# A change to a kernel

A Trainium2 kernel in raw Bass. Each change is traced through the code before it is run; then its result is given, and at the end why.

## The inputs

From the reference program:

~~~python
D_MODEL = 1024
BATCH = 1
SEQ = 512
DEPTH = 1
CHUNK = 64
MAX_STREAM_CHUNKS = 64
POOL_WINDOWS = (2, 4, 8, 16)
POOL_GROUPS = len(POOL_WINDOWS)
D_POOL = D_MODEL // 2
POOL_GW = D_POOL // POOL_GROUPS
D_CONV = D_MODEL // 2
CONV_WIDTH = 31
N_HEADS = 8
QK_NOPE = 64
QK_ROPE = 32
V_HEAD = 64
Q_LORA = 384
KV_LORA = 256
ROPE_THETA = 10000.0
Q_BLOCK = 128
N_BRANCH = 3
OFF_CONV = D_POOL
OFF_Q = OFF_CONV + 2 * D_CONV
OFF_KV = OFF_Q + Q_LORA
OFF_KR = OFF_KV + KV_LORA
OFF_GATE = OFF_KR + QK_ROPE
D_IN = OFF_GATE + N_BRANCH * D_MODEL
IN_SPLITS = (OFF_CONV, OFF_Q, OFF_KV, OFF_KR, OFF_GATE)
N_EXPERTS = 16
N_GROUPS = 4
EXPERTS_PER_GROUP = N_EXPERTS // N_GROUPS
TOPK_GROUPS = 1
TOP_K = 2
D_EXPERT = 512
MOE_BLOCK = 128
D_PLE = 256
DEEPNORM_ALPHA = (2 * DEPTH) ** 0.25
DEEPNORM_BETA = (8 * DEPTH) ** -0.25
LN_EPS = 1e-5
RMS_EPS = 1e-6
DEPTH_2 = 2
N_EVEN = (DEPTH_2 + 1) // 2
N_ODD = DEPTH_2 // 2
ALPHA = (2 * DEPTH_2) ** 0.25
BETA = (8 * DEPTH_2) ** -0.25
def setup_inputs(seed=0):
    out = dict(first_inputs(seed))
    for name, value in second_inputs(seed + 1).items():
        if name != "x":
            out[name + "_2"] = value
    return out
def setup_inputs(seed=0):
    import zlib
    import numpy as np
    out = dict(_drawn_inputs(seed))
    spreads = {}
    factors = {'conv_ln_b': 3.173,
     'q_norm_g': 5.097,
     'kv_norm_g': 4.255,
     'ssm_conv_b_2': 8.0,
     'ssm_d_2': 3.714,
     'ssm_norm_g_2': 8.0,
     'ffn_conv_b_2': 8.0}
    for name, (base, spread) in spreads.items():
        noise = np.random.default_rng([zlib.crc32(name.encode()), seed]).standard_normal(out[name].shape)
        drawn = base * np.exp(spread * noise) if base else spread * noise
        out[name] = jnp.asarray(drawn.astype(out[name].dtype))
    for name, factor in factors.items():
        out[name] = (out[name] * factor).astype(out[name].dtype)
    return out
~~~

## The kernel

This version passes the check below. Parts that the changes do not touch are left out, as marked.

~~~python
from contextlib import ExitStack
import numpy as np
import concourse.bass as bass
from concourse import mybir
F32 = mybir.dt.float32
I32 = mybir.dt.int32
ALU = mybir.AluOpType
ACT = mybir.ActivationFunctionType
AX = mybir.AxisListType
P = 128
S = 512
D = 1024
C8 = D // P
# ... lines 14 to 78 left out
class Count:
    def __init__(self, sem):
        self.sem, self.n, self.i, self.per = sem, 0, None, 0
    def inc(self, ins):
        ins.then_inc(self.sem, 1)
        self.n += 1
    def now(self, back=0):
        return self.n - back if self.i is None else self.i * self.per + (self.n - self.first * self.per - back)
# ... lines 87 to 95 left out
def build(nc, w_stream, x, p, positions, par, cst, sel16, x_tok, y_slots, out):
    with ExitStack() as ctx:
        def sb(name, cols, dt=F32):
            return ctx.enter_context(nc.sbuf_tensor(name, [P, cols], dt))
        def sem(name):
            return ctx.enter_context(nc.semaphore(name))
        ring = sb("ring", NS * SLAB * P)
        Xt, Rt, SQt = sb("X", C8 * S), sb("R", C8 * S), sb("SQ", C8 * S)
        X, R, SQ = (t[:, :].rearrange("p (c s) -> p c s", s=S) for t in (Xt, Rt, SQt))
# ... lines 105 to 109 left out
        bank = [ctx.enter_context(nc.psum_tensor(f"bank{i}", [P, S], F32)) for i in range(8)]
        slab_full = [sem(f"slab_full{i}") for i in range(NS)]
        slab_used = sem("slab_used")
        e_full, e_used = [sem(f"e_full{i}") for i in range(ES)], sem("e_used")
        e_mfull, e_afull, x_index, pool_waited = (
            sem(n) for n in ("e_mfull", "e_afull", "x_index", "pool_waited"))
        e_mout, e_aout = [sem(f"e_mout{i}") for i in range(4)], [sem(f"e_aout{i}") for i in range(4)]
        m_full, a_full = sem("m_full"), sem("a_full")
        m_out = [sem(f"m_out{i}") for i in range(4)]
        a_out = [sem(f"a_out{i}") for i in range(4)]
        constants_loaded, first_loaded, warm = sem("constants_loaded"), sem("first_loaded"), sem("warm")
        x_loaded = [sem(f"x_loaded{n}") for n in range(len(X_PARTS))]
        loaded, p_loaded, sel_loaded = sem("loaded"), sem("p_loaded"), sem("sel_loaded")
        dve_step, act_step = sem("dve_step"), sem("act_step")
        ln_centred, ln_rstd, ln_scaled = sem("ln_centred"), sem("ln_rstd"), sem("ln_scaled")
# ... lines 125 to 130 stand in the diff
            sem(n) for n in ("att_q", "att_v", "att_masked", "att_max", "att_rs", "att_prob"))
        merged = sem("merged")
        b_full = [sem(f"b_full{n}") for n in range(2)]
        b_prod, b_copy, b_sum, b_out, b_weights, b_inputs = (
            sem(n) for n in ("b_prod", "b_copy", "b_sum", "b_out", "b_weights", "b_inputs"))
        routed, xtok_sent, slots_known, experts_known, slots_split, table_known = (
            sem(n) for n in ("routed", "xtok_sent", "slots_known", "experts_known", "slots_split", "table_known"))
        tok_sum, y_filled, gate_done, r_early, in_gate = (
            sem(n) for n in ("tok_sum", "y_filled", "gate_done", "r_early", "in_gate"))
        half_summed, half_centred, half_squared, half_squares, half_scaled, half_done = (
            sem(n) for n in ("half_summed", "half_centred", "half_squared", "half_squares", "half_scaled", "half_done"))
        xg_loaded, yo_sent = [sem(f"xg_loaded{n}") for n in range(2)], [sem(f"yo_sent{n}") for n in range(2)]
        yg_loaded = [sem(f"yg_loaded{n}") for n in range(2 * NT)]
        sc_in, sc_y, xbc_conv, xbc_done, dt_e, dt_ln, a_neg, dt_ready = (
            sem(n) for n in ("sc_in", "sc_y", "xbc_conv", "xbc_done", "dt_e", "dt_ln", "a_neg", "dt_ready"))
        ssd_dx, ssd_prev, ssd_l, ssd_e, ssd_m, ssd_d, ssd_u, dte = (
            sem(n) for n in ("ssd_dx", "ssd_prev", "ssd_l", "ssd_e", "ssd_m", "ssd_d", "ssd_u", "dte"))
        ffn_conv, ffn_g, ffn_silu = sem("ffn_conv"), sem("ffn_g"), sem("ffn_silu")
        st_prod, st_copy, st_sum, st_out, st_weights, st_inputs = (
            sem(n) for n in ("st_prod", "st_copy", "st_sum", "st_out", "st_weights", "st_inputs"))
        f_e, f_ln, f_cum, f_rows, f_ones, acs_twice = (
            sem(n) for n in ("f_e", "f_ln", "f_cum", "f_rows", "f_ones", "acs_twice"))
        out_done = sem("out_done")
# ... lines 154 to 176 left out
        PLE = ar(_o["PLE"], 2)
# ... lines 178 to 218 left out
        DTB = ar(_s["DT"], 6)
        DT, DTE, ACS, TK = (arena[:, _s[n]:_s[n] + S] for n in ("DTV", "DTE", "ACS", "TK"))
# ... lines 221 to 225 left out
        H = S // 2
# ... lines 227 to 258 left out
        for stage, plain in PLAIN.items():
# ... lines 260 to 267 left out
        def st_at(kind, stage, p, n, i=None):
# ... lines 269 to 277 left out
        FB, F8 = ar(_x["F"], 6), ar(_x["F"] + 3072, 2)
        def head_tile(h):
            return A0["head"] + (h if h < 2 else 3 * (h // 2) - 1 + h % 2)
        def pair_tile(j):
            return A0["head"] + (3 * j + 4 if j < 6 else 17 + j)
        ATT = {
# ... lines 284 to 314 left out
        HALF = (slice(0, H), slice(H, S))
        SUM, SUMSQ = SQ[:, 0], SQ[:, 1]
        def part_of(name, h):
            return (slice(0, 3 * P), slice(3 * P, S))[h] if name == "lnf1" else HALF[h]
        def part_size(name, h):
            return part_of(name, h).stop - part_of(name, h).start
# ... lines 321 to 324 left out
        def r_square(name, m, h):
            return 12 * RNORM[name]["index"] + (m if m < 4 else m + 4 * h) + 1
# ... lines 327 to 335 left out
        def pp_tile(m, h=0):
            return T0["ple"] + (m if m < 4 else 4 + 6 * h + PLE_HALF[h].index((0, m)))
# ... lines 338 to 349 left out
        def a_ready(eng, t, i=None, per=0):
            eng.wait_ge(a_full, lin(i, per, t + 1))
        def m_read(eng, t, i=None, per=0):
            eng.wait_ge(m_out[t % 4], lin(i, per // 4, t // 4 + 1))
        def a_read(eng, t, i=None, per=0):
            eng.wait_ge(a_out[t % 4], lin(i, per // 4, t // 4 + 1))
# ... lines 356 to 367 left out
        def abank(t):
            return bank[4 + t % 4]
        @block.sync
        def _(sp):
# ... lines 372 to 435 left out
            for h in range(2):
                for k in range(C8):
                    sp.wait_ge(*done("lnf1", h, k))
# ... lines 439 to 442 left out
        def _(pe):
# ... lines 444 to 481 left out
            def stats(name, waits=(), between=None):
# ... lines 483 to 503 left out
            def provisional_mean(name):
# ... lines 505 to 510 left out
                pe.matmul(abank(t)[:, :], mean_p, R[:, 0], start=True, stop=True).then_inc(a_full, 1)
# ... lines 512 to 537 left out
            def r_stats(name, h):
# ... lines 539 to 545 left out
                pe.matmul(abank(t)[:, 0:part_size(name, h)], mean_d, R[:, 7, part_of(name, h)], start=False, stop=True).then_inc(a_full, 1)
                pe.wait_ge(r_squared, r_square(name, 7, h))
                pe.matmul(abank(t + 1)[:, 0:part_size(name, h)], mean_d, square_of(7)[:, part_of(name, h)], start=False, stop=True)\
                    .then_inc(a_full, 1)
            def last_tiles(name, rhs, free=None):
                for h in range(2):
                    for m in range(4, C8):
                        if free and h == 0:
                            st_tile_free(pe, free, m - 4)
                        between = (7, lambda: r_stats(name, 0)) if h == 1 and m == 4 else None
# ... lines 556 to 650 left out
            def products_of(stage, norm, between=None):
# ... lines 652 to 713 left out
                def inputs_summed(p, n, first):
                    if down:
                        if p < 3 and n == 1:
                            pe.wait_ge(st_inputs, t0 + GROUPS[p].stop)
                    elif first and stage != "gates":
                        pe.wait_ge(st_inputs, t0 + n)
# ... lines 720 to 1007 left out
            def ple_half(h, between={}):
                n0 = st["n"]
                for j, (gate, m) in enumerate(PLE_HALF[h]):
# ... lines 1011 to 1015 left out
                    chunks = Xr if gate else [PLE[:, k] for k in range(2)]
# ... lines 1017 to 1094 left out
            for g in range(2):
                t = A0["cb"] + g
                a_read(pe, t - 4)
                for c in range(NT):
                    cs = slice(c * P, (c + 1) * P)
# ... lines 1100 to 1123 left out
            for j in range(C8):
# ... lines 1125 to 1134 left out
                for c in range(NT):
                    cs = slice(c * P, (c + 1) * P)
# ... lines 1137 to 1207 left out
        def _(act):
# ... lines 1209 to 1215 left out
            def normalise(name, between=None):
# ... lines 1217 to 1219 left out
                act.activation(STD[:, :], abank(t)[:, :], ACT.Sqrt, bias=cm(n["eps"], 1),
                               scale=1.0 / (n["c"] * P)).then_inc(a_out[t % 4], 1)
                if between:
                    between()
                for k in range(n["c"]):
                    act.wait_ge(ln_scaled, n["scaled"] + k + 1)
                    b = pc(n["b"], k) if n["ln"] else cm("zero", 1)
                    gk = k + (4 if name == "grms1" else 0)
                    act.activation(n["dst"][:, k], n["src"][:, k], n["fn"], bias=b, scale=pc(n["g"], gk))\
                        .then_inc(ln_done, 1)
            def square(name, m, h=0):
                cs = slice(0, S) if m < 4 else part_of(name, h)
                if name in DOWN_OF and 0 < m < 4:
                    act.wait_ge(r_early, 3 * (RNORM[name]["index"] // 3) + m)
                elif m:
                    m_read(act, r_tile(name, m, h))
                else:
                    act.wait_ge(r_centred, RNORM[name]["index"] + 1)
                act.activation(square_of(m)[:, cs], R[:, m, cs], ACT.Square).then_inc(r_squared, 1)
            def deviation(name, h):
# ... lines 1240 to 1249 stand in the diff
            def residual_norm(name, first=0):
                for m in range(first, C8):
                    square(name, m)
# ... lines 1253 to 1260 stand in the diff
            def half_square(name, h):
                n = LN[name]
                for j in range(4):
                    act.wait_ge(half_centred, 8 * n["index"] + 4 * h + j + 1)
                    act.activation(pairs(SQ, j, h), pairs(n["src"], j, h), ACT.Square).then_inc(half_squared, 1)
            def half_deviation(name, h):
                t = A0[f"{name}_{h}"] + 1
                a_ready(act, t)
                act.activation(STD[:, HALF[h]], abank(t)[:, 0:H], ACT.Sqrt, bias=cm("ln_eps", 1))\
                    .then_inc(a_out[t % 4], 1)
            def half_scale_and_shift(name, h):
                n = LN[name]
                act.wait_ge(loaded, 32)
                for k in range(C8):
                    act.wait_ge(half_scaled, 8 * n["index"] + 4 * h + k // 2 + 1)
                    act.activation(X[:, k, HALF[h]], n["src"][:, k, HALF[h]], ACT.Identity, bias=pc(name + "_b", k),
                                   scale=pc(name + "_g", k)).then_inc(half_done, 1)
            def norm_act(name, between=None):
# ... lines 1279 to 1282 left out
            def attention(name, early, later=None):
# ... lines 1284 to 1294 left out
                def transposed(h, n, i=None):
                    t, at, w = transposed_tile(name, h, n), (0, 512, 896)[n], (512, 384, 384)[n]
                    a_ready(act, t, i, 8)
                    act.activation(a["PTS"][h % 2][:, at:at + w], abank(t)[:, 0:w], ACT.Copy).then_inc(a_out[t % 4], 1)
                def output(h, n, i=None):
# ... lines 1300 to 1302 left out
                    act.activation(o, abank(t)[:, 0:H], ACT.Copy).then_inc(a_out[t % 4], 1)
# ... lines 1304 to 1350 left out
            def copies(stage, p, i=None, behind=None):
                a, e, b, c = (st_bank(stage, n)[:, 0:H] for n in range(4))
                act.wait_ge(st_prod, st_at("prod", stage, p, 1, i))
                act.activation(b, a, ACT.Copy).then_inc(st_copy, 1)
# ... lines 1355 to 1357 left out
                act.activation(PROD[stage], e, ACT.Copy).then_inc(st_copy, 1)
# ... lines 1359 to 1363 left out
                act.activation(c, b, ACT.Copy).then_inc(st_copy, 1)
# ... lines 1365 to 1387 left out
            act.activation(UP[:, 3, 16:16 + S], mbank(t)[:, :], ACT.Copy).then_inc(m_out[t % 4], 1)
# ... lines 1389 to 1412 left out
            def split_heads(dst, t, j, scale):
                m_ready(act, t)
                act.activation(dst[0:64, 2 * j], mbank(t)[0:64, :], ACT.Copy, scale=scale).then_inc(act_step, 1)
# ... lines 1416 to 1421 left out
            def latent_values():
                for k in range(4):
                    t = A0["uv"] + k
                    a_ready(act, t)
                    act.activation(ATT["att"]["V"][:, k], abank(t)[:, :], ACT.Copy).then_inc(a_out[t % 4], 1)
            def pooled_chunks():
                for g in range(4):
                    t = A0["poolw"] + g
                    a_ready(act, t)
                    act.activation(ZB[:, g], abank(t)[:, :], ACT.Identity, bias=cm("zero", 1),
                                   scale=pc("pool_scale", g)).then_inc(a_out[t % 4], 1)
# ... lines 1433 to 1449 left out
            def branch_copy(p, q):
# ... lines 1451 to 1453 left out
                if q == 1:
                    if j:
                        act.wait_ge(b_out, 4 * j - 1)
                    act.activation(b, a, ACT.Copy).then_inc(b_copy, 1)
                elif q == 2:
                    if j:
                        act.wait_ge(b_sum, 2 * j)
                    act.activation(BPROD, e, ACT.Copy).then_inc(b_copy, 1)
                else:
                    if j:
                        act.wait_ge(b_out, 4 * j)
                    act.activation(c, b, ACT.Copy).then_inc(b_copy, 1)
# ... lines 1466 to 1485 left out
            def ple_gate(m, h=0):
                t, cs = pg_tile(m, h), HALF[h] if m >= 6 else slice(0, S)
                m_ready(act, t)
                act.activation(PG[:, m, cs], mbank(t)[:, 0:cs.stop - cs.start], ACT.Sigmoid).then_inc(m_out[t % 4], 1)
# ... lines 1490 to 1503 left out
            def finish(b, i=None, last=False):
                t = actt_tile(b)
                ea_ready(act, t, i)
                act.activation(ACTT, abank(t)[:, :], ACT.Copy).then_inc(e_aout[t % 4], 1)
# ... lines 1508 to 1513 left out
                act.activation(YO[:, b % 2, 0:S], ebank(t)[:, :], ACT.Copy).then_inc(e_mout[t % 4], 1)
# ... lines 1515 to 1539 left out
            def log1p_in(b, src_tile, bias):
# ... lines 1541 to 1543 left out
                act.activation(b[0:16, 5], abank(t)[64:80, :], ACT.Copy).then_inc(a_out[t % 4], 1)
            def log1p_exp(b, n):
                act.wait_ge(dt_ln, 2 * n + 1)
                act.activation(b[0:16, 2], b[0:16, 1], ACT.Exp, scale=-1.0).then_inc(dt_e, 1)
# ... lines 1548 to 1550 left out
            def to_ends():
                act.wait_ge(dte, 1)
                for c in range(NT):
                    last = ACS[0:16, (c + 1) * P - 1:(c + 1) * P]
                    ins = act.activation(DTE[0:16, c * P:(c + 1) * P], ACS[0:16, c * P:(c + 1) * P], ACT.Exp,
                                         bias=last, scale=-1.0)
# ... lines 1557 to 1563 left out
            act.activation(stat[0:16, 50:51], pc("a_log", 0, slice(0, 16)), ACT.Exp).then_inc(a_neg, 1)
            for n in range(4):
                act.wait_ge(st_prod, ST["s_in"]["prod"] + n + 1)
                act.activation((IN1, IN2)[n % 2][:, n // 2], st_bank("s_in", n)[:, :], ACT.Copy).then_inc(st_out, 1)
            for q in range(2, 12):
                copies("s_in", q)
                if q == 2:
                    log1p_in(DTB, "dt", "dt_bias")
                if q == 3:
# ... lines 1573 to 1579 stand in the diff
            for q in range(6):
                copies("s_in", 12 + q)
                if q:
# ... lines 1583 to 1597 left out
            a_ready(act, t)
            act.activation(TK[:, 0:192], abank(t)[:, 0:192], ACT.Copy).then_inc(a_out[t % 4], 1)
            for g in range(2):
                t = A0["btok"] + g
                a_ready(act, t)
                act.activation(BT[:, g], abank(t)[:, :], ACT.Copy).then_inc(a_out[t % 4], 1)
            for g in range(2):
                t = A0["cb"] + g
                a_ready(act, t)
                act.activation(CBS[:, g], abank(t)[:, :], ACT.Copy).then_inc(a_out[t % 4], 1)
            for n in range(6):
                t = A0["state"] + n
                a_ready(act, t)
                act.activation(SQ[:, n], abank(t)[:, :], ACT.Copy).then_inc(a_out[t % 4], 1)
# ... lines 1612 to 1628 left out
            def ffn(layer, after):
# ... lines 1630 to 1641 left out
                for n in range(4):
                    act.wait_ge(st_prod, ST[stage]["prod"] + n + 1)
                    act.activation(FP[:, n, 2:2 + S], st_bank(stage, n)[:, :], ACT.Copy).then_inc(st_out, 1)
# ... lines 1645 to 1662 left out
            def heads_of(j, cs, v):
                for h in range(2):
                    ins = act.activation(QK[0:64, 2 * j + h, cs], v[64 * h:64 * h + 64, :], ACT.Copy,
                                         scale=ATT["fatt"]["scale"] if j < C8 else 1.0)
# ... lines 1667 to 1689 left out
            for q in range(NT):
                t = T0["fv"] + q
                m_ready(act, t)
                act.activation(ATT["fatt"]["V"][:, q, 0:S], mbank(t)[:, :], ACT.Copy).then_inc(m_out[t % 4], 1)
            def more_values():
                for q in range(NT):
                    t = A0["fv"] + q
                    a_ready(act, t)
                    act.activation(ATT["fatt"]["V"][:, q, S:2 * S], abank(t)[:, :], ACT.Copy).then_inc(a_out[t % 4], 1)
# ... lines 1699 to 1702 left out
        def _(dve):
            step = Count(dve_step)
            def sync():
                dve.wait_ge(dve_step, step.now())
            def norm_dve(name, between=None):
# ... lines 1708 to 1722 left out
                dve.reciprocal(RSTD[:, :], STD[:, :]).then_inc(ln_rstd, 1)
# ... lines 1724 to 1728 left out
            def attention(name):
# ... lines 1730 to 1742 left out
                def probabilities(h, part, i=None):
# ... lines 1744 to 1746 left out
                    dve.reciprocal(stat[:, 28 + c:30 + c], stat[:, c:c + 2]).then_inc(att_rs, 1)
# ... lines 1748 to 1773 left out
            def sums_of_weights(stage, p, i=None):
                first, each = STAGE_SLABS[stage]
                slab = first + each * p
                def blocks(q, n=1):
                    at = ((slab + q // 2) % NS) * SLAB * P + (q % 2) * S
                    return ring[:, at:at + n * S]
                for n in (slab, slab + 1):
                    dve.wait_ge(slab_full[n % NS], lin(i, 16, 16 * (n // NS + 1)))
                s = SUMS[stage][p % 2]
                step.inc(dve.tensor_tensor(s[:, 0:2], blocks(2, 2).rearrange("p (q n) -> p q n", q=2),
                                           blocks(0).rearrange("p (q n) -> p q n", q=1).to_broadcast([P, 2, S]),
                                           ALU.subtract))
                sync()
                step.inc(dve.tensor_tensor(s[:, 2], s[:, 1], blocks(2), ALU.add))
                sync()
                dve.tensor_tensor(s[:, 3], blocks(1), s[:, 2], ALU.subtract).then_inc(st_weights, 1)
            def sums_of_gates(k, i=None):
# ... lines 1791 to 1801 left out
                dve.tensor_tensor(t(3), x21, t(1), ALU.subtract).then_inc(st_inputs, 1)
# ... lines 1803 to 1815 left out
            def sums_of_inputs(stage, norm):
                t0 = ST[stage]["inputs"]
                lo, hi = XE[:, :, :, 0:H], XE[:, :, :, H:S]
                dve.wait_ge(*done(norm, 1, 6))
                dve.tensor_tensor(TS[:, 0], lo[:, :, 0], hi[:, :, 0], ALU.subtract).then_inc(st_inputs, 1)
                dve.wait_ge(*done(norm, 1, 7))
                dve.wait_ge(st_inputs, t0 + 1)
                dve.tensor_tensor(TS[:, 1], hi[:, :, 1], TS[:, 0], ALU.subtract).then_inc(st_inputs, 1)
                dve.scalar_tensor_tensor(out=TS[:, 2], in0=hi[:, :, 0], scalar=-1.0, in1=hi[:, :, 1],
                                         op0=ALU.mult, op1=ALU.subtract).then_inc(st_inputs, 1)
                dve.wait_ge(st_inputs, t0 + 2)
                dve.tensor_tensor(TS[:, 3], lo[:, :, 1], TS[:, 1], ALU.subtract).then_inc(st_inputs, 1)
            def residual_norm(name, last_gate=None):
                n = RNORM[name]
                index, alpha, t0 = n["index"], n["alpha"], A0[name]
# ... lines 1831 to 1833 left out
                def shift(m):
# ... lines 1835 to 1841 left out
                    else:
                        ins.then_inc(a_out[t0 % 4], 1)
                def add_tile(m, h):
                    cs = full if m < 4 else part_of(name, h)
                    t = r_tile(name, m, h)
                    m_ready(dve, t)
                    sync()
                    dve.tensor_tensor(R[:, m, cs], base(m)[:, cs], mbank(t)[:, 0:cs.stop - cs.start], ALU.add)\
                        .then_inc(m_out[t % 4], 1)
                def add_sum(m, h):
                    cs = full if m < 4 else part_of(name, h)
                    m_read(dve, r_tile(name, m, h))
                    sync()
                    step.inc(dve.tensor_tensor(SUM[:, cs], R[:, 0, cs] if m == 1 else SUM[:, cs], R[:, m, cs], ALU.add))
                def add_square(m, h):
                    cs = full if m < 4 else part_of(name, h)
                    dve.wait_ge(r_squared, r_square(name, m, h))
                    sync()
                    ins = dve.tensor_tensor(SUMSQ[:, cs], SUMSQ[:, cs], square_of(m)[:, cs], ALU.add)
                    if m == 6:
                        ins.then_inc(r_sums, 1)
                    else:
                        step.inc(ins)
                def variance(h):
                    t, cs = t0 + 2 + 2 * h, part_of(name, h)
                    a_ready(dve, t)
                    dve.wait_ge(r_mean2, 2 * index + h + 1)
                    dve.tensor_tensor(STD[:, cs], abank(t)[:, 0:part_size(name, h)], RSTD[:, cs], ALU.subtract).then_inc(r_var, 1)
                    dve.wait_ge(r_var, 2 * index + h + 1)
                    dve.engine_nop().then_inc(a_out[t % 4], 1)
                def centre_chunk(k, h):
                    t, cs = t0 + 1 + 2 * h, part_of(name, h)
                    ins = dve.tensor_tensor(R[:, k, cs], R[:, k, cs], abank(t)[:, 0:part_size(name, h)], ALU.subtract)
# ... lines 1875 to 1881 left out
                def inverse(h):
                    dve.wait_ge(r_std, 2 * index + h + 1)
                    step.inc(dve.reciprocal(RSTD[:, part_of(name, h)], STD[:, part_of(name, h)]))
# ... lines 1885 to 1895 stand in the diff
                    return 3 * (index // 3) + m
                def first_four(stage):
                    for u in range(6):
                        m1, m2 = 2 * (u // 3), 2 * (u // 3) + 1
                        a_, _, b_, c_ = (st_bank(stage, n)[:, 0:H] for n in range(4))
                        def add(m, e, v, first=u % 3 == 0):
                            r = quarters(R[:, m], e)
                            if first:
                                return dve.scalar_tensor_tensor(out=r, in0=quarters(X[:, m], e), scalar=alpha,
                                                                in1=by_quarter(v), op0=ALU.mult, op1=ALU.add)
                            return dve.tensor_tensor(r, r, by_quarter(v), ALU.add)
# ... lines 1907 to 1913 stand in the diff
                        step.inc(add(m2, 1, PROD[stage]))
                        dve.wait_ge(st_prod, st_at("prod", stage, u, 4))
                        add(m1, 0, a_).then_inc(st_out, 1)
# ... lines 1917 to 1922 stand in the diff
                            a_ready(dve, t0)
                            centre_tile(0, r_centred)
# ... lines 1925 to 1927 left out
                            step.inc(dve.tensor_tensor(SUM, R[:, 0], R[:, 1], ALU.add))
# ... lines 1929 to 1940 left out
                    add_square(1, 0)
# ... lines 1942 to 1946 left out
                def four_tiles():
# ... lines 1948 to 1955 left out
                    for m in range(1, 4):
# ... lines 1957 to 1959 left out
                        if m > 1:
                            add_square(m - 1, 0)
# ... lines 1962 to 1965 left out
                for m in range(4, C8):
                    add_tile(m, 0)
                    if m < C8 - 1:
                        if name not in DOWN_OF:
                            shift(m + 1)
                        add_sum(m, 0)
                    if m > 4 or name not in DOWN_OF:
                        add_square(m - 1, 0)
                a_read(dve, t0)
                add_tile(4, 1)
                add_sum(4, 1)
                variance(0)
                centre(0)
                inverse(0)
# ... lines 1980 to 1989 stand in the diff
                if name == "lnf1":
                    centre_chunk(0, 1)
# ... lines 1992 to 2003 stand in the diff
                    inverse(1)
                    scale(1)
            def half_centre(name, h):
                t, v = A0[f"{name}_{h}"], LN[name]["src"]
                a_ready(dve, t)
                for j in range(4):
                    dve.tensor_tensor(pairs(v, j, h), pairs(v, j, h), twice(abank(t)[:, 0:H]), ALU.subtract)\
# ... lines 2011 to 2035 left out
            dve.memset(R[:, 7, 0:H], 0.0).then_inc(warm, 1)
# ... lines 2037 to 2075 left out
            def conv_taps(first, last):
                for n in range(first, last):
# ... lines 2078 to 2084 left out
                    else:
                        dve.wait_ge(dve_step, step.now(1))
# ... lines 2087 to 2183 left out
            def sums_of_branch(p):
# ... lines 2185 to 2194 left out
                dve.tensor_tensor(s[:, 3], blocks(1), s[:, 2], ALU.subtract).then_inc(b_weights, 1)
            def sums_of_branch_inputs(g):
# ... lines 2197 to 2204 left out
                dve.tensor_tensor(t[:, 3], lo[:, :, 1], t[:, 1], ALU.subtract).then_inc(b_inputs, 1)
# ... lines 2206 to 2376 left out
            dve.tensor_tensor(INBLK, BEGUN[:, :, 0:NB], BEGUN[:, :, 1:NB + 1], ALU.subtract).then_inc(slots_split, 1)
# ... lines 2378 to 2428 left out
            block_of_slots(3)
            rounds = rounds_to_run(dve)
            with dve.Fori(0, rounds) as i:
# ... lines 2432 to 2447 stand in the diff
                if n == 0:
                    step.inc(dve.tensor_scalar(MT[:, q], y, w, None, ALU.mult))
# ... lines 2450 to 2456 left out
            def ln2_add(h):
                sync()
                t = A0[f"mout{h}"]
                for j in range(4):
                    a_ready(dve, t + j)
                    dve.tensor_tensor(pairs(R, j, h), pairs(R, j, h),
                                      abank(t + j)[:, :].rearrange("p (k s) -> p k s", s=H), ALU.add)\
                        .then_inc(a_out[(t + j) % 4], 1)
                    if j == 2:
                        a_read(dve, t)
                        a_read(dve, t + 1)
                        step.inc(dve.tensor_tensor(half_sums(h), pairs(R, 0, h), pairs(R, 1, h), ALU.add))
                a_read(dve, t + 2)
                sync()
                dve.tensor_tensor(half_sums(h), half_sums(h), pairs(R, 2, h), ALU.add).then_inc(half_summed, 1)
                a_read(dve, t + 3)
            for m in range(6):
                ple(m)
            token_outputs(0)
            token_output(1, 0)
            ple(6)
            token_output(1, 1)
            ple(7)
            ln2_add(0)
# ... lines 2481 to 2492 stand in the diff
            half_inverse("ln2", 1)
            def log1p_abs(b, src_tile):
                x_, ab = b[0:16, 0], b[0:16, 1]
# ... lines 2496 to 2498 left out
                step.inc(dve.tensor_scalar(ab, x_, -1.0, None, ALU.mult))
                sync()
                dve.tensor_tensor(ab, ab, x_, ALU.max).then_inc(dt_ln, 1)
            def log1p_sum(b, n):
                e, u, o = b[0:16, 2], b[0:16, 3], b[0:16, 5]
                dve.wait_ge(dt_e, 2 * n + 1)
                dve.tensor_scalar(u, e, 1.0, None, ALU.add).then_inc(dt_ln, 1)
                dve.wait_ge(dt_ln, 2 * n + 2)
# ... lines 2507 to 2516 stand in the diff
                step.inc(dve.tensor_tensor(o, o, ln, ALU.add))
                sync()
            def time_steps():
                x_, ab, o = (DTB[0:16, k] for k in (0, 1, 5))
                step.inc(dve.tensor_scalar(x_, x_, 0.0, None, ALU.max))
                sync()
                step.inc(dve.tensor_tensor(DT[0:16, :], x_, o, ALU.add))
# ... lines 2524 to 2529 stand in the diff
                    ins = dve.tensor_tensor_scan(ACS[0:16, cs], ones[0:16, :], ab[:, cs], 0.0, ALU.mult, ALU.add)
                ins.then_inc(dte, 1)
# ... lines 2532 to 2544 left out
            for m in range(8):
                if m == 1:
                    sums_of_weights("s_in", 2)
# ... lines 2548 to 2557 left out
                                                      op0=ALU.mult, op1=ALU.add))
                if m == 2:
                    log1p_abs(DTB, "dt")
# ... lines 2561 to 2570 stand in the diff
            for m in range(4):
                shared_sums("s_in", 8 + m, IN2[:, m % 2, H:S])
                tiles_ready("s_in", 8 + m)
# ... lines 2574 to 2614 left out
            def finish_pair(j):
                t = pair_tile(j)
                a_ready(dve, t)
                dve.scalar_tensor_tensor(out=YY[:, 8 + j], in0=XBC[:, j], scalar=pc("ssm_d", j), in1=abank(t)[:, :],
                                         op0=ALU.mult, op1=ALU.add).then_inc(a_out[t % 4], 1)
                a_read(dve, t)
                dve.tensor_tensor(YY[:, 8 + j], YY[:, 8 + j], ZS[:, j], ALU.mult).then_inc(sc_y, 1)
            for j in range(C8):
                for h in (2 * j, 2 * j + 1):
                    t = head_tile(h)
                    dve.wait_ge(ssd_u, h + 1)
                    for c in range(NT):
                        cs = slice(c * P, (c + 1) * P)
                        if h >= 2 and c == 0:
                            dve.wait_ge(ssd_m, h - 1)
                        dve.scalar_tensor_tensor(out=LB[:, h % 2, cs], in0=abank(t)[:, cs],
                                                 scalar=TK[:, 16 * c + h:16 * c + h + 1], in1=cm("mask_ssd"),
# ... lines 2632 to 2639 stand in the diff
                    dve.tensor_tensor(MB[:, h % 2], LB[:, h % 2], CBS[:, g], ALU.mult).then_inc(ssd_m, 1)
                    f = slice((h % 8) * 64, (h % 8) * 64 + 64)
                    for c in (1, 2):
# ... lines 2643 to 2646 left out
                        dve.wait_ge(ssd_prev, 2 * h + c)
                if j < 4:
                    t = T0["sout"] + j
# ... lines 2650 to 2655 stand in the diff
            for n in range(4):
                m_read(dve, T0["sout"] + n)
            residual_norm("lnm0")
# ... lines 2659 to 2721 left out
            def forgetting():
                x_, ab, o = FB[0:16, 0], FB[0:16, 1], FB[0:16, 5]
# ... lines 2724 to 2727 left out
                for c in range(NT):
                    cs = slice(c * P, (c + 1) * P)
# ... lines 2730 to 2732 left out
                dve.tensor_scalar(F8[0:16, 0], ab, 1.0, None, ALU.mult).then_inc(f_cum, 1)
                dve.tensor_scalar(F8[0:16, 1], ab, -1.0, None, ALU.mult).then_inc(f_cum, 1)
            QK = ar(_x["QH"], 32)
            sums_of_inputs("fqk", "lnf0")
            sums_of_weights("fqk", 2)
            for p in range(2, C8):
                third_sum("fqk", p)
                if p < C8 - 1:
                    sums_of_weights("fqk", p + 1)
                dve.wait_ge(st_prod, st_at("prod", "fqk", p, 5))
                for h in range(2):
                    r = slice(64 * h, 64 * h + 64)
                    ins = dve.tensor_tensor(QK[0:64, 4 * p + 2 + h, HALF[1]], st_bank("fqk", 3)[r, 0:H], PROD["fqk"][r],
                                            ALU.add)
                ins.then_inc(st_sum, 1)
                if p == 2:
                    log1p_abs(FB, "f")
# ... lines 2750 to 2755 stand in the diff
                if p in (2, 3, 6, 7):
                    n = (2, 3, 6, 7).index(p)
                    dve.memset(QK[64:66, 8 * n:8 * n + 8], 1.0).then_inc(f_ones, 1)
            attention("fatt")
            residual_norm("lnm1")
            ffn(1, "lnf1")
        @block.gpsimd
        def _(pool):
# ... lines 2764 to 2840 left out
            for h in range(SSM_H):
                pool.wait_ge(ssd_u, h + 1)
                if h >= 2:
                    a_ready(pool, pair_tile(h // 2 - 1))
# ... lines 2845 to 2852 left out
            pool.wait_ge(f_rows, 32)
            def all_values():
                for q in range(NT):
# ... lines 2856 to 2861 stand in the diff
def _tiles(w, a=0, b=None):
    return _blocks(w, range(a, w.shape[1] if b is None else b, P))
# ... lines 2864 to 3024 left out
~~~

## The check

Each version is built for the chip and then run in the instruction-level simulator with its race detector on. The run must end, and the outputs must be finite and agree with the reference within bounds. A version can fail by a data race, a semaphore race, a deadlock, NaN or inf, wrong values, a read of memory that it has not written, or a refusal by the build. The simulator fills memory that was never written with NaN and refuses most reads of bytes that still belong to an earlier tile. The race detector takes semaphore waits and drains, with what follows from them, as order. Queue order serves between TensorE's matmuls and transposes, except in the row-tile case below; on another engine it does not order a compute instruction's write after an earlier compute instruction's read, whatever the distance. It also counts as data races, when nothing orders them, two engines on one PSUM bank and 32-partition quadrant, reads included; two matmuls from different row tiles of one tiling mode into one bank and quadrant; and two Pool instructions in which different Q7 cores both read or both write the same 16 partitions, the cores being counted from each operand's start partition. A wait on an engine's compute instruction covers its earlier compute instructions. Most reads of SBUF or PSUM bytes last written under another tensor's name are refused, padding included.

## Change 1, to the kernel above

~~~diff
--- before.py
+++ after.py
@@ -125,6 +125,7 @@
         ln_squared, ln_done = sem("ln_squared"), sem("ln_done")
         r_centred, r_squared, r_sums, r_mean2, r_var, r_std, r_scaled, x_done = (
             sem(n) for n in ("r_centred", "r_squared", "r_sums", "r_mean2", "r_var", "r_std", "r_scaled", "x_done"))
+        last_mean, last_centred = (sem(n) for n in ("last_mean", "last_centred"))
         conv_in, pads_zero, pool_mixed, rope_q, k_rope, k_rope_in = (
             sem("conv_in"), sem("pads_zero"), sem("pool_mixed"), sem("rope_q"), sem("k_rope"), sem("k_rope_in"))
         att_q, att_v, att_masked, att_max, att_rs, att_prob = (
@@ -1240,10 +1241,12 @@
                 n, t, cs = 2 * RNORM[name]["index"] + h, A0[name] + 1 + 2 * h, part_of(name, h)
                 a_ready(act, t)
                 act.activation(RSTD[:, cs], abank(t)[:, 0:part_size(name, h)], ACT.Square).then_inc(r_mean2, 1)
+                if name == "lnf1" and h == 1:
+                    act.activation(SUM[:, cs], abank(t)[:, 0:part_size(name, h)], ACT.Copy).then_inc(last_mean, 1)
                 act.wait_ge(r_var, n + 1)
                 act.activation(STD[:, cs], STD[:, cs], ACT.Sqrt, bias=cm("ln_eps", 1)).then_inc(r_std, 1)
-            def scale_and_shift(name, h):
-                for k in range(C8):
+            def scale_and_shift(name, h, chunks=range(C8)):
+                for k in chunks:
                     act.wait_ge(r_scaled, 16 * RNORM[name]["index"] + 8 * h + k + 1)
                     act.activation(X[:, k, part_of(name, h)], R[:, k, part_of(name, h)], ACT.Identity, bias=pc(name + "_b", k),
                                    scale=pc(name + "_g", k)).then_inc(x_done, 1)
@@ -1253,8 +1256,13 @@
                 square(name, 4, 1)
                 deviation(name, 0)
                 square(name, 5, 1)
-                scale_and_shift(name, 0)
-                square(name, 6, 1)
+                if name == "lnf1":
+                    scale_and_shift(name, 0, range(5))
+                    square(name, 6, 1)
+                    scale_and_shift(name, 0, range(5, C8))
+                else:
+                    scale_and_shift(name, 0)
+                    square(name, 6, 1)
                 square(name, 7, 1)
                 deviation(name, 1)
                 scale_and_shift(name, 1)
@@ -1573,7 +1581,7 @@
                     log1p_exp(DTB, 0)
                 if q == 4:
                     log1p_ln(DTB, 0)
-                if q == 6:
+                if q == 7:
                     to_ends()
                 free = (sc_in, q - 1) if q >= 2 else None
                 outputs("s_in", q, IN1[:, q % 2], IN2[:, q % 2], free1=free, free2=free)
@@ -1885,11 +1893,13 @@
                 def scale_chunk(k, h):
                     dve.tensor_tensor(R[:, k, part_of(name, h)], R[:, k, part_of(name, h)], RSTD[:, part_of(name, h)], ALU.mult)\
                         .then_inc(r_scaled, 1)
-                def scale(h):
+                def scale(h, between=None):
                     sync()
                     a_read(dve, t0 + 1 + 2 * h)
                     for k in range(C8):
                         scale_chunk(k, h)
+                        if between and k == 3:
+                            between()
                 def centre_tile(m, ready):
                     dve.tensor_tensor(R[:, m], R[:, m], abank(t0)[:, :], ALU.subtract).then_inc(ready, 1)
                 def early_tile(m):
@@ -1907,7 +1917,7 @@
                         third_sum(stage, u)
                         if u == 0:
                             last_gate()
-                        if u < 5:
+                        if u < 5 and u != 2:
                             sums_of_weights(stage, u + 1)
                         dve.wait_ge(st_out, st_at("out", stage, u, 0))
                         dve.wait_ge(st_sum, st_at("sum", stage, u, 0))
@@ -1917,6 +1927,8 @@
                         dve.wait_ge(st_prod, st_at("prod", stage, u, 5))
                         sync()
                         add(m2, 1, c_, False).then_inc(st_sum, 1)
+                        if u == 2:
+                            sums_of_weights(stage, 3)
                         if u == 0:
                             sums_of_gates(FT // 2 - 1)
                         if u == 3:
@@ -1980,10 +1992,15 @@
                 add_tile(5, 1)
                 add_sum(5, 1)
                 add_square(4, 1)
-                scale(0)
-                add_tile(6, 1)
-                add_sum(6, 1)
-                add_square(5, 1)
+                def sixth():
+                    add_tile(6, 1)
+                    add_sum(6, 1)
+                    add_square(5, 1)
+                if name == "lnf1":
+                    scale(0, sixth)
+                else:
+                    scale(0)
+                    sixth()
                 add_square(6, 1)
                 add_tile(7, 1)
                 variance(1)
@@ -1992,12 +2009,12 @@
                     centre_chunk(1, 1)
                     inverse(1)
                     for k in range(C8):
-                        if k < C8 - 2:
+                        if k < 3:
                             centre_chunk(k + 2, 1)
-                        if k == C8 - 1:
-                            a_read(dve, t0 + 3)
+                        if k < 5:
+                            dve.wait_ge(dve_step, step.now(1 if k < 3 else 0))
                         else:
-                            dve.wait_ge(dve_step, step.now(1 if k + 2 < C8 - 1 else 0))
+                            dve.wait_ge(last_centred, k - 4)
                         scale_chunk(k, 1)
                 else:
                     centre(1)
@@ -2432,16 +2449,21 @@
                 block_of_slots(4, i)
                 block_of_slots(5, i)
             half_out(LAST, rounds, True)
-            def ple(m, h=0):
+            def ple_product(m, h=0):
                 cs = slice(0, S) if m < 4 else HALF[h]
                 t = pp_tile(m, h)
                 m_read(dve, pg_tile(m, h))
                 m_ready(dve, t)
                 dve.tensor_tensor(PG[:, m, cs], PG[:, m, cs], mbank(t)[:, 0:cs.stop - cs.start], ALU.mult)\
                     .then_inc(m_out[t % 4], 1)
-                m_read(dve, t)
+            def ple_sum(m, h=0):
+                cs = slice(0, S) if m < 4 else HALF[h]
+                m_read(dve, pp_tile(m, h))
                 step.inc(dve.scalar_tensor_tensor(out=R[:, m, cs], in0=X[:, m, cs], scalar=ALPHA1, in1=PG[:, m, cs],
                                                   op0=ALU.mult, op1=ALU.add))
+            def ple(m, h=0):
+                ple_product(m, h)
+                ple_sum(m, h)
             def token_output(q, n):
                 dve.wait_ge(yg_loaded[2 * q + n], 16)
                 y, w = YG[:, 2 * q + n], DWT[:, 4 * n + q:4 * n + q + 1]
@@ -2481,12 +2503,13 @@
             token_outputs(2)
             half_centre("ln2", 0)
             half_add_squares("ln2", 0)
-            ple(4, 1)
+            ple_product(4, 1)
             token_outputs(3)
-            ple(5, 1)
             half_inverse("ln2", 0)
-            ple(6, 1)
-            ple(7, 1)
+            for m in range(5, C8):
+                ple_product(m, 1)
+                ple_sum(m - 1, 1)
+            ple_sum(C8 - 1, 1)
             ln2_add(1)
             half_centre("ln2", 1)
             half_add_squares("ln2", 1)
@@ -2507,10 +2530,10 @@
                 step.inc(dve.tensor_scalar(o, u, -1.0, None, ALU.add))
                 sync()
                 step.inc(dve.tensor_tensor(o, e, o, ALU.subtract))
+            def log1p_inverse(b):
+                step.inc(dve.reciprocal(b[0:16, 1], b[0:16, 3]))
             def log1p_rest(b, n):
-                ab, u, ln, o = (b[0:16, k] for k in (1, 3, 4, 5))
-                step.inc(dve.reciprocal(ab, u))
-                sync()
+                ab, ln, o = (b[0:16, k] for k in (1, 4, 5))
                 step.inc(dve.tensor_tensor(o, o, ab, ALU.mult))
                 sync()
                 dve.wait_ge(dt_e, 2 * n + 2)
@@ -2524,6 +2547,8 @@
                 sync()
                 dve.wait_ge(a_neg, 1)
                 step.inc(dve.tensor_scalar(ab, DT[0:16, :], stat[0:16, 50:51], -1.0, ALU.mult, ALU.mult))
+            def decay_sums():
+                ab = DTB[0:16, 1]
                 sync()
                 for c in range(NT):
                     cs = slice(c * P, (c + 1) * P)
@@ -2561,10 +2586,14 @@
                 if m == 3:
                     log1p_sum(DTB, 0)
                 if m == 4:
+                    log1p_inverse(DTB)
+                if m == 5:
+                    sync()
                     log1p_rest(DTB, 0)
-                if m == 5:
                     time_steps()
                 if m == 6:
+                    decay_sums()
+                if m == 7:
                     dve.wait_ge(a_neg, 2)
                     dve.tensor_tensor(DTE[0:16, :], DTE[0:16, :], DT[0:16, :], ALU.mult).then_inc(dt_ready, 1)
             sync()
@@ -2632,8 +2661,10 @@
                                                  op0=ALU.subtract, op1=ALU.add).then_inc(ssd_d, 1)
                     dve.wait_ge(ssd_d, 4 * h + 4)
                     dve.engine_nop().then_inc(a_out[t % 4], 1)
-                if j:
+                if 0 < j < C8 - 1:
                     finish_pair(j - 1)
+                if j == C8 - 1:
+                    a_ready(dve, pair_tile(j - 1))
                 for h in (2 * j, 2 * j + 1):
                     g = h // 8
                     dve.wait_ge(ssd_l, h + 1)
@@ -2650,6 +2681,7 @@
                     m_ready(dve, t)
                     dve.scalar_tensor_tensor(out=FIRST[:, j], in0=X[:, 4 + j], scalar=ALPHA2, in1=mbank(t)[:, :],
                                              op0=ALU.mult, op1=ALU.add).then_inc(m_out[t % 4], 1)
+            finish_pair(C8 - 2)
             norm_dve("grms0")
             finish_pair(C8 - 1)
             norm_dve("grms1")
@@ -2750,6 +2782,8 @@
                 if p == 3:
                     log1p_sum(FB, 1)
                 if p == 4:
+                    log1p_inverse(FB)
+                    sync()
                     log1p_rest(FB, 1)
                 if p == 5:
                     forgetting()
@@ -2856,6 +2890,11 @@
                     m_read(pool, T0["fv"] + q)
                     a_read(pool, A0["fv"] + q)
             attention("fatt", all_values)
+            pool.wait_ge(last_mean, 1)
+            pool.wait_ge(r_squared, r_square("lnf1", 7, 1))
+            for k in range(5, C8):
+                v = R[:, k, part_of("lnf1", 1)]
+                pool.tensor_tensor(v, v, SUM[:, part_of("lnf1", 1)], ALU.subtract).then_inc(last_centred, 1)
 def _blocks(w, cols):
     k = w.shape[0] // P
     return [w[i * P:(i + 1) * P, c:c + P] for c in cols for i in range(k)]
~~~

### Trace

1. Hunks in order.
- 125: new semaphores `last_mean`, `last_centred`.
- 1240: for lnf1, h=1, ACT copies `abank(t)` into `SUM[:, cs]` and increments `last_mean`; `scale_and_shift` takes `chunks`.
- 1253: lnf1 puts `square(name, 6, 1)` after chunk 4 of `scale_and_shift(name, 0)`.
- 1573: `to_ends()` moves from q=6 to q=7.
- 1885: `scale` gets a hook after k=3.
- 1907, 1917: `sums_of_weights(stage, 3)` moves later in trip u=2, behind the add that increments `st_sum`.
- 1980: lnf1 runs `sixth` inside `scale(0)`.
- 1992: DVE centres chunks 0..4 only, drops `a_read(dve, t0 + 3)`, waits `last_centred` for 5..7.
- 2432, 2481: `ple` split into product and sum, reordered for h=1.
- 2507, 2524, 2561, 2750: `log1p_inverse` and `decay_sums` split out and shifted.
- 2632, 2650: `finish_pair(6)` moves behind the j loop.
- 2856: Pool centres `R[:, 5..7]` with `SUM`.

2. PSUM bank of the mean. In `deviation("lnf1", 1)` t = A0+3, the tile that `centre_chunk(k, 1)` reads as `abank(t0 + 1 + 2 * h)`. Both cover columns 0:128, all 128 partitions. The Trainium skill, "PSUM — Partial Sum Buffer", states that two engines on one bank and quadrant collide, reads against reads included. How did the passing code separate them? ACT's `Square` of that bank increments `r_mean2`. DVE's `variance(1)` runs `dve.wait_ge(r_mean2, 2 * index + h + 1)`, and `centre_chunk(0, 1)` follows. So the one ACT read finished before the DVE reads.

3. The new ACT `Copy` reads `abank(t)` behind the `Square` and increments only `last_mean`. Does DVE wait for it before centring? DVE order: `variance(1)`, `centre_chunk(0, 1)`, `centre_chunk(1, 1)`, `inverse(1)`.
- `a_ready(dve, t)` in `variance` waits on PE.
- The `r_mean2` wait names the `Square`, which precedes the copy. A wait on a compute instruction covers earlier compute instructions of that engine, not later ones.
- `dve.wait_ge(r_var, ...)` waits on DVE's own subtract.
- `last_mean` is waited only by `pool.wait_ge(last_mean, 1)`.
- The first wait that covers the copy is `dve.wait_ge(r_std, ...)` in `inverse(1)`, on the `Sqrt` after the copy. It orders chunks 2, 3, 4 but comes after chunks 0 and 1.

In the other direction, ACT's `act.wait_ge(r_var, n + 1)` stands after the copy, and `a_ready(act, t)` waits on PE. Lines 1875 to 1881, the tail of `centre_chunk`, are left out; they follow the subtract and predate `last_mean`. The copy and the DVE reads for chunks 0 and 1 are thus unordered on one bank and all four quadrants, both released by the same `Square`. This is a data race.

4. ACT's write of `SUM[:, 384:512]`. Earlier accessors: `add_sum(6, 1)` and PE's read of the sums. The copy follows `a_ready(act, t)`, on the final matmul of `r_stats(name, 1)`, which covers earlier PE reads. PE's wait on the sums (lines 539 to 545) is left out. `add_square(6, 1)` increments `r_sums` after a `sync()` that covers `add_sum(6, 1)`. `SUM` is `SQ[:, 0]`; whether `square_of` overlaps it is not printed. No finding here.

5. Pool block. Operands are SBUF, all starting at partition 0, legal for Pool; each core stays on its own partitions. R chunk 5 and 6: ACT squared them before `square(name, 7, 1)`, and the wait on `r_square("lnf1", 7, 1)` covers those reads and, through `m_read`, DVE's writes. PE reads `R[:, 7]` in the matmul behind `a_ready(act, t)`, so `last_mean` covers it. DVE's `add_sum` reads of R precede `add_tile(7, 1)`, whose `m_out` ACT waits on. Counts: k=5, 6, 7 give 1, 2, 3; DVE waits `k - 4` = 1, 2, 3. These match, with no cycle: Pool needs nothing from DVE beyond `add_tile(7, 1)`.

6. DVE loop, provided each centre increments `step`. k=0: centre 2, `step.now(1)` is the reciprocal, covering centres 0, 1. k=1: centre 3, wait covers centre 2. k=2: centre 4, wait covers centre 3. k=3, 4: `step.now(0)` covers centre 4. The increment of `a_out[(t0 + 3) % 4]` on the last chunk presumably vanishes with its only printed wait; lnf1 is the last norm.

7. `sixth` and ACT. DVE scales chunks 0..3, then `add_tile(6, 1)` waits PE, `add_square(5, 1)` waits `square(name, 5, 1)`, which ACT issues before `scale_and_shift`. DVE then scales chunk 4; ACT passes `r_scaled` for chunk 4 and squares tile 6. The `r_squared` order stays 5, 6, 7. No cycle appears.

8. `sums_of_weights(stage, 3)` late. It needs `slab_full` for trip 3, which PE frees by finishing earlier trips; DVE's u=2 waits need products of trip 2 only. It writes `SUMS[stage][1]`, last read in trip 1, covered by the `st_prod` wait for u=2, product 5. `st_weights` keeps its count.

9. `ple`. `ple_sum(4, 1)` waits `m_out` of its own product. Products 4..7 keep their order, so `m_out` counts stand. `ln2_add(1)` opens with `sync()`, covering the last sum. DVE frees tile 4's bank before `token_outputs(3)`, as before.

10. log1p. At m=4 the reciprocal writes `b[0:16, 1]` as before; at m=5 `sync()` precedes the multiply. `log1p_rest` ends in `sync()` before `time_steps`. `decay_sums` starts with `sync()` and increments `dte` at m=6. ACT's `to_ends` at q=7 follows `copies("s_in", 7)`; both sides moved one step, as did the `a_neg >= 2` wait. Lines 2548 to 2557 are left out. The FB call keeps inverse, sync, rest.

11. `finish_pair(6)`. `pair_tile(6)` = head+23, `pair_tile(7)` = head+24; `head_tile(14)` = head+20, `head_tile(15)` = head+21. The matmuls of pair 6 read `MB[:, 0..1]` of heads 12, 13, and the retained `a_ready(dve, pair_tile(j - 1))` keeps heads 14, 15 from overwriting them. Pair 7 reuses the bank of head+20, released by the `engine_nop`. `a_out` increments stay in order per slot, and `sc_y` for pair 6 still precedes `norm_dve("grms0")`.

12. Weighing. The other hunks close on printed waits or rest on omitted lines without a visible fault. The race of step 3 exists on every schedule for a detector that goes by semaphore order: ACT's copy against `centre_chunk(0, 1)` and `centre_chunk(1, 1)` on `abank(A0["lnf1"] + 3)`. The forecast is a data race by PSUM bank conflict in the last norm.

Verdict before the run: it fails with a data race (chance of passing: 6 in 100).

### Result

The version failed with a data race.

~~~text
PsumBankConflict: PSUM bank conflict (core 0): DVE READ(bank5) and the earlier Activation READ(bank5) both use PSUM bank 5, partitions 0-31, and nothing orders them: the earlier instruction is Activation instruction #1292 and engine DVE is only synchronized with Activation instructions through #1291.
Prior Instruction I-9401 : ACT Activation out=[dt.float32@SQ_set+384:[[4096, 128], [1, 128]]] in=[dt.float32@bank5_set:[[512, 128], [1, 128]], 0, 1, 0] func=ActivationFunctionType.Copy  update:S[last_mean]++1
Current Instruction I-13988 : DVE TensorTensor out=[dt.float32@R_set+384:[[4096, 128], [1, 128]]] in=[dt.float32@R_set+384:[[4096, 128], [1, 128]], dt.float32@bank5_set:[[512, 128], [1, 128]]] op=AluOpType.subtract  update:S[dve_step]++1
~~~

## Trying a fix

Step 3 found this fault. Activation #1292 is the `Copy` into `SUM` from bank5, `last_mean` its only increment; DVE I-13988 subtracts into `R_set+384`, which matches `centre_chunk(0, 1)`. DVE is synchronized through #1291 only, so it needs a wait on `last_mean` there, which covers chunk 1 too.

~~~diff
--- before.py
+++ after.py
@@ -2006,4 +2006,5 @@
                 variance(1)
                 if name == "lnf1":
+                    dve.wait_ge(last_mean, 1)
                     centre_chunk(0, 1)
                     centre_chunk(1, 1)
~~~

The wait puts the copy before every DVE read of the mean's bank. No cycle arises: the copy needs only PE's mean and the `Square`, and stands ahead of ACT's wait on `r_var`. `last_mean` has one increment, so count 1 is exact. `variance(1)` reads the next bank. The remaining risk is a later fault in the Pool centring or at a left-out line, though the printed counts for `last_centred` and `r_squared` agree. Chance of passing: 85 in 100.

The patched version passed the check.

The run confirms that the wait on `last_mean` orders the mean's bank and brings no deadlock; the patched version was not run on a chip. It cures the fault. All of the change stays; given up is only the overlap of the copy with the subtracts of chunks 0 and 1. Another place, not run, would be `r_mean2`, incremented by the copy instead of the `Square` in that half, with Pool then waiting on that count in place of `last_mean`. No hunk was tested alone.

## Why change 1 failed

The check counts two engines on one PSUM bank and quadrant as a race unless something orders them, reads included, and a wait on a compute instruction covers that instruction and its engine's compute instructions before it, not later ones. Before the change the `Square` was the only ACT read of this tile in `deviation`, so the wait on `r_mean2` in `variance(1)` protected the subtracts.

A chip could be harmed too, if the two reads overlap in time (not run): colliding readers mostly get wrong data, by the page that step 2 names.

The trace in hindsight. The forecast was right, and step 3 decided it. One detail of step 4 is false: `a_ready(act, t)` does not wait on the final matmul of `r_stats(name, 1)` but on the last one into the mean's tile, and a matmul of `square_of(7)` into `abank(t + 1)` is issued after it. This does not touch the forecast, and the patched version, which keeps the copy, shows no race there. The message shows chunk 0's subtract incrementing `dve_step`, which step 6 assumed. Steps 3, 4, 6, 8 and 10 rested partly on left-out lines; step 11 took the readers of `MB` in pair 6 from unprinted PE code. The patched version keeps all those hunks unchanged, so together they are clear under the check, not shown clear on a chip. The trace named no second fault, and the run of the patched version showed none.

To carry over. When a change adds an access by one engine to a PSUM bank and quadrant that another engine also accesses, reads included, look for an order between the two in either direction. A wait of the second engine gives it if it names the new instruction or a later compute instruction of that engine; a wait on the instruction before it does not, and unless something else orders them the two accesses race.
